# A change to a kernel

A Trainium2 kernel in Tile. Each change is traced through the code before it is run; then its result is given, and at the end why.

## The inputs

From the reference program:

~~~python
D_MODEL = 1024
BATCH = 1
SEQ = 256
DEPTH = 4
DEC_BATCH = 8
DEC_SEQ = 1
PAST_LEN = 2048
PAGE_SIZE = 128
N_MIXERS = 3
N_POOL_LAYERS = (DEPTH + 2) // 3
N_GDN_LAYERS = (DEPTH + 1) // 3
N_RET_LAYERS = DEPTH // 3
POOL_WINDOWS = (2, 4, 8, 16)
N_POOL_GROUPS = len(POOL_WINDOWS)
POOL_GROUP = D_MODEL // N_POOL_GROUPS
POOL_BUF = max(POOL_WINDOWS) - 1
GDN_HEADS = 8
GDN_DK = D_MODEL // GDN_HEADS
GDN_DV = D_MODEL // GDN_HEADS
GDN_CONV = 4
GDN_CONV_CH = GDN_HEADS * (2 * GDN_DK + GDN_DV)
GDN_IN = GDN_CONV_CH + GDN_HEADS * GDN_DV + 2 * GDN_HEADS
RET_HEADS = 8
RET_DK = D_MODEL // RET_HEADS
RET_DV = 2 * RET_DK
RET_IN = 2 * RET_HEADS * RET_DK + 2 * RET_HEADS * RET_DV
ROPE_BASE = 10000.0
D_FF = -(-8 * D_MODEL // (3 * 256)) * 256
CHUNK = 64
DN_ALPHA = (2 * DEPTH) ** 0.25
DN_BETA = (8 * DEPTH) ** -0.25
LN_EPS = 1e-5
RMS_EPS = 1e-6
kernel_name = 'hybrid_pool_gdn_retention_decode_step'
F32 = jnp.float32
~~~

The reference program's inputs, by name, type and shape:

~~~text
x_prompt: float32 [1, 256, 1024]
x_sample: float32 [8, 1, 1024]
state_pool: float32 [2, 8, 15, 1024]
state_gdn_conv: float32 [1, 8, 3, 3072]
state_gdn: float32 [1, 8, 8, 128, 128]
state_ret: float32 [1, 8, 8, 128, 256]
pool_w: float32 [2, 4, 256, 256]
pool_scale: float32 [2, 1024]
gdn_w_in: float32 [1, 1024, 4112]
gdn_conv_w: float32 [1, 4, 3072]
gdn_a_log: float32 [1, 8]
gdn_dt_bias: float32 [1, 8]
gdn_norm_g: float32 [1, 128]
gdn_w_out: float32 [1, 1024, 1024]
ret_w_in: float32 [1, 1024, 6144]
ret_w_out: float32 [1, 2048, 1024]
ffn_w13: float32 [4, 1024, 5632]
ffn_w2: float32 [4, 2816, 1024]
ln_g: float32 [4, 2, 1024]
ln_b: float32 [4, 2, 1024]
~~~

## The kernel

This version passes the check below. Parts that the changes do not touch are left out, as marked.

~~~python
import math
from contextlib import ExitStack
import numpy as np
import concourse.bass as bass
import concourse.tile as tile
from concourse import mybir
from concourse.bass import ds
from concourse._compat import with_exitstack
F32 = mybir.dt.float32
F32R = mybir.dt.float32r
AF = mybir.ActivationFunctionType
ALU = mybir.AluOpType
ADD, SUB, MUL, MAX, MIN, POW = ALU.add, ALU.subtract, ALU.mult, ALU.max, ALU.min, ALU.pow
AX = mybir.AxisListType
P = 128
TP = 256
NB = 8
T = TP + NB
KB = 8
DEPTH = 4
FB = 22
H = 8
ALPHA = (2 * DEPTH) ** 0.25
LN_EPS = 1e-5
RMS_EPS = 1e-6
DK = 128
# ... lines 27 to 29 left out
GS = 8
# ... lines 31 to 43 left out
VL, VN = {}, 0
# ... lines 45 to 47 left out
def make_consts():
# ... lines 49 to 80 left out
    sc = DK ** -0.5
    rope[:, 0], rope[:, 1], rope[:, 2], rope[:, 3] = cos2, sin2, cos2 * sc, sin2 * sc
    dec = np.zeros((H, P, 384))
# ... lines 84 to 91 left out
def body(ctx: ExitStack, tc: tile.TileContext, ap):
    nc = tc.nc
    V, S, G, PE = nc.vector, nc.scalar, nc.gpsimd, nc.tensor
    pers = ctx.enter_context(tc.tile_pool(name="pers", bufs=1))
    wp = ctx.enter_context(tc.tile_pool(name="wp", bufs=3))
    lnp = ctx.enter_context(tc.tile_pool(name="lnp", bufs=1))
    pmm = ctx.enter_context(tc.tile_pool(name="pmm", bufs=4, space=bass.MemoryType.PSUM))
    psm = ctx.enter_context(tc.tile_pool(name="psm", bufs=4, space=bass.MemoryType.PSUM))
    drp = ctx.enter_context(tc.tile_pool(name="drp", bufs=2, space=bass.MemoryType.DRAM))
# ... lines 101 to 103 left out
    xh = pers.tile([P, KB, T], F32R, name="xh")
    xl = pers.tile([P, KB, T], F32R, name="xl")
# ... lines 106 to 110 left out
    def W(name, i, n=1):
        o, _ = VL[name]
        return vec[:, o + i:o + i + n]
    ident, U, neg, ones, o1024, o256 = (C(n) for n in ("ident", "u", "neg", "ones", "o1024", "o256"))
    mhalf = pers.tile([P, 24], F32, name="mhalf")
# ... lines 116 to 126 left out
    def nm(s):
        uid[0] += 1
        return f"{s}_{uid[0]}"
    def mm_ps():
        return pmm.tile([P, T + 2], F32, tag="mm", name=nm("mm"))
    def sm_ps(shape):
        return psm.tile(shape, F32, tag="sm", name=nm("sm"))
# ... lines 134 to 142 left out
        raw = wp.tile([P, CW], F32, tag="raw", name=nm("raw"))
# ... lines 144 to 151 left out
    def proj2(src, rh, rl):
        n = rh.shape[2]
        hl = chunk(src)
        p0, p1 = mm_ps(), mm_ps()
        for k in range(KB):
            for e, ps in enumerate((p0, p1)):
                mm3(ps[:, :n], hl[k // 4], (k % 4) * 256 + e * 128, 128, rh[:, k], rl[:, k], k == 0, k == KB - 1)
        return p0, p1
    class LN:
        def __init__(self, idx, defer):
# ... lines 162 to 164 left out
            self.s1 = lnp.tile([P, T], F32, tag="s1", name=nm("s1"))
            self.s2 = lnp.tile([P, T], F32, tag="s2", name=nm("s2"))
            if defer:
                self.zh = pers.tile([P, KB, T + 2], F32R, tag="xz", name=nm("zh"), bufs=2)
                self.zl = pers.tile([P, KB, T + 2], F32R, tag="xz", name=nm("zl"), bufs=2)
# ... lines 170 to 173 left out
        def centre(self, m):
# ... lines 175 to 179 left out
            sq = lnp.tile([P, T], F32, tag="sq", name=nm("sq"), bufs=2)
# ... lines 181 to 203 left out
        def stats(self):
# ... lines 205 to 218 left out
            V.scalar_tensor_tensor(r, t, 1.5, r, ADD, MUL)
            V.tensor_tensor(mr, mr, r, MUL)
            self.r, self.mr = r, mr
            self.ng = lnp.tile([P, KB], F32, tag="ng", name=nm("ng"))
            G.tensor_scalar(self.ng, W("lng", self.idx * 8, 8), -1.0, None, MUL)
        def apply(self, m, split=True):
            u = lnp.tile([P, T], F32, tag="u", name=nm("u"), bufs=2)
            S.activation(u, self.mr, AF.Identity, scale=self.ng[:, m:m + 1], bias=W("lnb", self.idx * 8 + m))
            y = lnp.tile([P, T], F32, tag="y", name=nm("y"), bufs=2)
            V.scalar_tensor_tensor(y, self.d[:, m], self.g(m), self.r, MUL, MUL)
            G.tensor_tensor(x[:, m], y, u, ADD)
            if split:
                S.copy(xh[:, m], x[:, m])
                V.tensor_tensor(xl[:, m], x[:, m], xh[:, m].bitcast(F32), SUB)
        def unfold(self, ps, out, n=P):
            wc = lnp.tile([P, 2], F32, tag="wc", name=nm("wc"), bufs=2)
            S.activation(wc[:n], ps[:n, T:T + 2], AF.Copy)
            V.tensor_scalar(wc[:n, 0:1], wc[:n, 0:1], -1.0, None, MUL)
            u = lnp.tile([P, T], F32, tag="u", name=nm("u"), bufs=2)
            S.activation(u[:n], self.mr[:n], AF.Identity, scale=wc[:n, 0:1], bias=wc[:n, 1:2])
            V.tensor_tensor(out, ps[:n, 0:T], self.r[:n], MUL)
            G.tensor_tensor(out, out, u[:n], ADD)
    def resid(ln, m, ps):
        V.scalar_tensor_tensor(ln.d[:, m], x[:, m], ALPHA, ps, MUL, ADD)
        ln.block(m)
    def ffn(l, pln):
        with tc.tile_pool(name=f"ffn{l}", bufs=1) as fp:
            gh = fp.tile([P, FB, T], F32R, name=nm("gh"))
            gl = fp.tile([P, FB, T], F32R, name=nm("gl"))
            def evac(j, pa, pb):
                s = fp.tile([P, T], F32, tag="s", name=nm("s"), bufs=2)
                S.activation(s, pa, AF.Silu)
                V.tensor_tensor(s, s, pb, MUL)
                S.copy(gh[:, j], s)
                V.tensor_tensor(gl[:, j], s, gh[:, j].bitcast(F32), SUB)
            for j in range(FB):
                if j < ND:
                    pss = proj2(ap["w13"][l, j], pln.zh, pln.zl)
                    if j == 0:
                        pln.stats()
                    ab = [fp.tile([P, T], F32, tag="ab", name=nm("ab"), bufs=4) for _ in range(2)]
                    for e in range(2):
                        pln.unfold(pss[e], ab[e])
                    evac(j, *ab)
                    for m in range(KB * j // ND, KB * (j + 1) // ND):
                        pln.apply(m)
                else:
                    pa, pb = proj2(ap["w13"][l, j], xh, xl)
# ... lines 267 to 280 left out
            if not ln.defer:
                ln.stats()
                for m in range(KB):
                    ln.apply(m, split=False)
# ... lines 285 to 287 left out
    def pool_layer(l, j, _):
        with tc.tile_pool(name=f"pool{l}", bufs=1) as pp:
            st = pp.tile([P, KB, NB, 15], F32, name=nm("st"))
            nc.scalar.dma_start(st, ap["pst"][j])
# ... lines 292 to 294 left out
            ss = pp.tile([P, KB, NB], F32, name=nm("ss"))
            for g in range(4):
                win = 2 << g
                b0 = 2 * g
                V.tensor_reduce(ss[:, b0:b0 + 2], st[:, b0:b0 + 2, :, 16 - win:15], AX.X, ADD)
# ... lines 300 to 305 left out
            for g in range(4):
# ... lines 307 to 309 left out
                src = xb
                for i in range(g + 1):
                    sh = 1 << i
                    dst = pp.tile([P, 2, T], F32, tag=f"s{'g' if g == 3 else ''}", name=nm("sw"), bufs=2)
                    E.tensor_tensor(dst[:, :, sh:TP], src[:, :, sh:TP], src[:, :, 0:TP - sh], ADD)
                    S.copy(dst[:, :, 0:sh], src[:, :, 0:sh])
                    src = dst
                V.tensor_tensor(dst[:, :, TP:T], ss[:, b0:b0 + 2], xb[:, :, TP:T], ADD)
                V.tensor_tensor(dst[:, :, 0:16], dst[:, :, 0:16], co[:, b0:b0 + 2], MUL)
                V.scalar_tensor_tensor(dst, dst, 1.0 / (2 << g), xb, MUL, SUB)
                S.copy(ph[:, b0:b0 + 2], dst)
                V.tensor_tensor(pl[:, b0:b0 + 2], dst, ph[:, b0:b0 + 2].bitcast(F32), SUB)
                S.mul(ax[:, b0:b0 + 2], xb, ALPHA)
                for e in range(2):
                    ps = mm_ps()
                    for kk in range(2):
                        mm3(ps[:, 0:T], hl[g // 2], (g % 2) * 512 + kk * 256 + e * 128, 128, ph[:, b0 + kk], pl[:, b0 + kk], kk == 0, kk == 1)
                    m = b0 + e
                    V.scalar_tensor_tensor(ln.d[:, m], ps[:, 0:T], W("psc", j * 8 + m), ax[:, m], MUL, ADD)
                    ln.block(m)
            npt = pp.tile([P, KB, NB, 15], F32, name=nm("npt"))
            G.tensor_copy(npt[:, :, :, 0:14], st[:, :, :, 1:15])
            G.tensor_copy(npt[:, :, :, 14], x[:, :, TP:T])
            nc.scalar.dma_start(ap["pool_s"][j], npt)
            npp = pp.tile([P, KB, 15], F32, name=nm("npp"))
            G.tensor_copy(npp, x[:, :, TP - 15:TP])
            nc.scalar.dma_start(ap["pool_p"][j], npp)
            return ln
    def out_proj2(src, nk, o, ln, ms):
        hl = chunk(src)
        pss = [mm_ps() for _ in ms]
        for k in range(nk):
            for e, ps in enumerate(pss):
                t = k * len(ms) + e
# ... lines 344 to 357 stand in the diff
        nc.scalar.dma_start(wba, ap["gba"])
        cs = gp.tile([P, 24, 3, NB], F32, name="cs")
        nc.scalar.dma_start(cs, ap["gcs"])
        lev = gp.tile([P, 7, P], F32, name="lev")
        nc.scalar.dma_start(lev, ap["lev"])
        kd = [gp.tile([P, NB * 40], F32, name=f"kd{i}") for i in range(2)]
        for t in kd:
            G.memset(t, 0.0)
        pre = gp.tile([P, 24, NB], F32, name="pre")
        ptmp = gp.tile([P, 24, NB], F32, name="ptmp")
        cw = vec[:, VL["cw"][0]:VL["cw"][0] + 96].rearrange("p (b j) -> p b j", j=4)
        for j in range(3):
            dst = pre if j == 0 else ptmp
            G.tensor_tensor(dst, cs[:, :, j], cw[:, :, j:j + 1].to_broadcast([P, 24, NB]), MUL)
            if j:
                G.tensor_tensor(pre, pre, ptmp, ADD)
        cvp = gp.tile([P, 24, 3], F32, name="cvp")
        for j in range(2):
            G.tensor_copy(cs[:, :, j], cs[:, :, j + 1])
        def conv(ps, blk, dst):
            w = lambda j: W("cw", blk * 4 + j)
            S.activation(dst[:, 0:TP], ps[:, 0:TP], AF.Copy, scale=w(3))
            V.scalar_tensor_tensor(dst[:, TP:T], ps[:, TP:T], w(3), pre[:, blk], MUL, ADD)
            for j in (2, 1, 0):
                o = 3 - j
                V.scalar_tensor_tensor(dst[:, o:TP], ps[:, 0:TP - o], w(j), dst[:, o:TP], MUL, ADD)
# ... lines 384 to 406 stand in the diff
            mm3(psb[:16], (bh, bl), k * 16, 16, pln.zh[:, k], pln.zl[:, k], k == 0, k == KB - 1)
        pln.stats()
        baf = gp.tile([16, T], F32, tag="ab", name="baf", bufs=2)
        pln.unfold(psb, baf, 16)
        pst = sm_ps([P, 3, 16])
        ba = gp.tile([P, 3, 16], F32, name="ba")
        V.memset(ba, 0.0)
        for t in range(3):
            n = P if t < 2 else NB
            PE.transpose(pst[:n, t], baf[:, t * P:t * P + n], ident[:16, :16])
        V.tensor_copy(ba[:, 0:2], pst[:, 0:2])
        V.tensor_copy(ba[:NB, 2], pst[:NB, 2])
        bc = lambda a: a.unsqueeze(1).to_broadcast([P, 3, 8])
        def gt(name):
            return gp.tile([P, 3, 8], F32, name=name)
        g, s, s2, po = (gt(n) for n in ("g", "gs", "gs2", "gpo"))
        ex = gp.tile([P, 3, 16], F32, name="ex")
        rc = gp.tile([P, 3, 16], F32, name="rc")
        beta, e = rc[:, :, 0:8], ex[:, :, 8:16]
        G.tensor_tensor(g, ba[:, :, 8:16], bc(W("dtb", 0, 8)), ADD)
        G.tensor_scalar(ex[:, :, 0:8], ba[:, :, 0:8], -1.0, None, MUL)
        V.scalar_tensor_tensor(e, g, -1.0, g, MUL, MIN)
        S.activation(ex, ex, AF.Exp)
        G.tensor_scalar(rc[:, :, 0:8], ex[:, :, 0:8], 1.0, None, ADD)
        G.tensor_scalar(rc[:, :, 8:16], e, 2.0, None, ADD)
        V.reciprocal(rc, rc)
        G.tensor_tensor(s, rc[:, :, 8:16], e, MUL)
        G.tensor_tensor(s2, s, s, MUL)
        G.tensor_scalar(po, s2, 1.0 / 15, 1.0 / 13, MUL, ADD)
        for c in (11, 9, 7, 5, 3, 1):
            G.tensor_tensor(po, po, s2, MUL)
            G.tensor_scalar(po, po, 1.0 / c, None, ADD)
# ... lines 439 to 441 left out
        G.tensor_tensor(g, po, g, ADD)
        ea = gp.tile([P, 8], F32, name="ea")
# ... lines 444 to 446 left out
        psg = sm_ps([P, 4, 8])
        for t in range(2):
            PE.matmul(psg[:, t], U, g[:, t], start=True, stop=True)
            PE.matmul(psg[:, 2 + t], ones, g[:, t], start=True, stop=True)
        gc = gp.tile([P, 2, 8], F32, name="gc")
        V.tensor_copy(gc, psg[:, 0:2])
        dec = pers.tile([P, 8, 2, P], F32, tag="d", name="dec")
        for hh in range(4):
            pr = sm_ps([P, 2, 2, P])
            for h in range(2):
                for c in range(2):
                    hd = 2 * hh + h
                    PE.transpose(pr[:, h, c], gc[:, c, hd:hd + 1].to_broadcast([P, P]), ident)
                    V.scalar_tensor_tensor(dec[:, hd, c], pr[:, h, c], gc[:, c, hd:hd + 1], neg, SUB, MIN)
            S.activation(dec[:, 2 * hh:2 * hh + 2], dec[:, 2 * hh:2 * hh + 2], AF.Exp)
        egc, egk = gt("egc"), gt("egk")
        egl = gp.tile([P, 8], F32, name="egl")
        V.tensor_tensor(egk[:, 0:2], psg[:, 2:4], gc, SUB)
        S.activation(egk[:, 0:2], egk[:, 0:2], AF.Exp)
        S.activation(egl, psg[:, 3], AF.Exp)
        S.activation(egc[:, 0:2], gc, AF.Exp)
        S.activation(egc[:NB, 2], g[:NB, 2], AF.Exp)
        zb = gp.tile([P, 1], F32, name="zb")
        V.tensor_scalar(zb, dec[:, 7, 1, 127:128], 0.0, None, MUL)
        gdg = gp.tile([NB, NB, 8], F32, name="gdg")
        V.tensor_tensor(gdg, egc[:NB, 2].unsqueeze(1).to_broadcast([NB, NB, 8]),
                        ident[:NB, :NB].unsqueeze(2).to_broadcast([NB, NB, 8]), MUL)
        pse = sm_ps([P, NB, 8])
        PE.matmul(pse.rearrange("p b h -> p (b h)"), ones[:NB], gdg.rearrange("p b h -> p (b h)"), start=True, stop=True)
# ... lines 476 to 584 stand in the diff
                return lm
            lm = level(0)
# ... lines 587 to 628 stand in the diff
            yield
            ps1 = sm_ps([P, 2, P])
# ... lines 631 to 636 stand in the diff
                PE.matmul(pv1[:, h], nwk[:, h], s1[:, h], start=False, stop=True)
            S.copy(v1, pv1)
            yield
            po_ = sm_ps([P, 2, 2, P])
            for h in range(2):
                PE.matmul(po_[:, h, 0], at[:, h, 0], u0[:, h], start=True, stop=True)
            for h in range(2):
# ... lines 644 to 706 stand in the diff
            out_proj2(ap["gwo"][c], KB, lambda k: (oht[0][:, k], oht[1][:, k]), ln, (2 * c, 2 * c + 1))
        return ln
    def ret_layer(l, pln):
        rp = ctx2.enter_context(tc.tile_pool(name="ret", bufs=1))
        rope = rp.tile([P, 4, T], F32, name="rope")
        nc.scalar.dma_start(rope, ap["rope"])
        qd = [rp.tile([P, NB * 8], F32, name=f"qd{i}") for i in range(2)]
        for t in qd:
            G.memset(t, 0.0)
        zeta = C("zeta").rearrange("p (c h) -> p c h", c=2)
        oht = {}
        def qkv(h):
            pss = proj2(ap["rwi"][3 * h], *((pln.zh, pln.zl) if h == 0 else (xh, xl)))
            if h == 0:
                pln.stats()
                for q in range(2):
                    ab = rp.tile([P, T], F32, tag="ab", name=nm("ab"), bufs=2)
                    pln.unfold(pss[q], ab)
                    pss = pss[:q] + (ab,) + pss[q + 1:]
                for m in range(4):
                    pln.apply(m)
            qk = rp.tile([P, 2, T], F32, tag="qk", name=nm("qk"), bufs=2)
            for q in range(2):
                sw = rp.tile([P, T], F32, tag="sw", name=nm("sw"), bufs=2)
                S.copy(sw[0:64], pss[q][64:128, 0:T])
                S.copy(sw[64:128], pss[q][0:64, 0:T])
                V.tensor_tensor(qk[:, q], pss[q][:, 0:T], rope[:, 2 * q], MUL)
                G.tensor_tensor(sw, sw, rope[:, 2 * q + 1], MUL)
                V.tensor_tensor(qk[:, q], qk[:, q], sw, ADD)
            pvs = proj2(ap["rwi"][3 * h + 1], *((pln.zh, pln.zl) if h == 0 else (xh, xl)))
            vt = rp.tile([P, 2, T], F32, tag="vt", name=nm("vt"), bufs=2)
            for e in range(2):
                if h == 0:
                    pln.unfold(pvs[e], vt[:, e])
                else:
                    S.copy(vt[:, e], pvs[e][:, 0:T])
            if h == 0:
                for m in range(4, KB):
                    pln.apply(m)
            return qk, vt
        def chain(h, qk, vt):
# ... lines 748 to 750 left out
            st = rp.tile([P, NB, 256], F32, tag="st", name=nm("st"), bufs=2)
            nc.scalar.dma_start(st, ap["rst"][h])
            psc = sm_ps([P, 384])
            PE.matmul(psc[:, 0:TP], qk[:, 1, 0:P], qk[:, 0, 0:TP], start=True, stop=True)
            PE.matmul(psc[:, TP:384], qk[:, 1, P:TP], qk[:, 0, P:TP], start=True, stop=True)
            pt = rp.tile([P, 384], F32, tag="pt", name=nm("pt"), bufs=2)
            V.tensor_tensor(pt, psc, dt, MUL)
            pv = sm_ps([P, 2, 256])
            for c in range(2):
                for e in range(2):
                    PE.transpose(pv[:, c, e * P:(e + 1) * P], vt[:, e, c * P:(c + 1) * P], ident)
            v = rp.tile([P, 2, 256], F32, tag="v", name=nm("v"), bufs=2)
            S.copy(v, pv)
            pk = sm_ps([P, 2, P])
            for c in range(2):
                PE.transpose(pk[:, c], qk[:, 1, c * P:(c + 1) * P], ident)
            kz = rp.tile([P, 2, P], F32, tag="kz", name=nm("kz"), bufs=2)
            V.tensor_tensor(kz, pk, zeta[:, :, h:h + 1].to_broadcast([P, 2, P]), MUL)
            po = sm_ps([P, 2, 256])
            PE.matmul(po[:, 0], pt[:, 0:P], v[:, 0], start=True, stop=True)
            PE.matmul(po[:, 1], pt[:, P:TP], v[:, 0], start=True, stop=False)
            PE.matmul(po[:, 1], pt[:, TP:384], v[:, 1], start=False, stop=True)
            pst = sm_ps([P, 256])
# ... lines 774 to 776 left out
            S.copy(sp, pst)
            nc.sync.dma_start(ap["ret_p"][h], sp)
            pvs = sm_ps([P, 256])
            for e in range(2):
                PE.transpose(pvs[:NB, e * P:(e + 1) * P], vt[:, e, TP:T], ident)
            vs = rp.tile([NB, 256], F32, tag="vs", name=nm("vs"), bufs=2)
            S.copy(vs, pvs[:NB])
            qp = rp.tile([P, NB], F32, tag="qp", name=nm("qp"), bufs=2)
            V.tensor_tensor(qp, qk[:, 0, TP:T], qk[:, 1, TP:T], MUL)
            pqd = sm_ps([P, 1])
            PE.matmul(pqd[:NB], qp, ones[:, 0:1], start=True, stop=True)
            qs = rp.tile([NB, 1], F32, tag="qs", name=nm("qs"), bufs=2)
            V.tensor_copy(qs, pqd[:NB])
            qdt = qd[h % 2]
            V.tensor_scalar(qdt[:, ds(0, NB, 9)], qk[:, 0, TP:T], gam, None, MUL)
            pos = sm_ps([P, 256])
            for b in range(NB):
                PE.matmul(pos[:NB], qdt[:, b * 8:(b + 1) * 8], st[:, b], start=(b == 0), stop=(b == NB - 1))
            os_ = rp.tile([NB, 256], F32, tag="os", name=nm("os"), bufs=5)
            V.scalar_tensor_tensor(os_, vs, qs, pos[:NB], MUL, ADD)
            vd = drp.tile([NB, 256], F32, tag="vd", name=nm("vd"))
            nc.scalar.dma_start(vd, vs)
            S.mul(st, st, gam)
            for half in range(2):
                vbc = rp.tile([P, 4, 256], F32, tag="vbc", name=nm("vbc"), bufs=1)
                nc.scalar.dma_start(vbc, vd[4 * half:4 * half + 4].rearrange("b e -> (b e)").partition_broadcast(P).rearrange("p (b e) -> p b e", b=4))
                for b in range(4):
                    bb = 4 * half + b
                    V.scalar_tensor_tensor(st[:, bb], vbc[:, b], qk[:, 1, TP + bb:TP + bb + 1], st[:, bb], MUL, ADD)
            nc.sync.dma_start(ap["ret_s"][h], st)
            mv = rp.tile([P, 3, 2], F32, tag="mv", name=nm("mv"), bufs=2)
            V.memset(mv[:, 2], 1.0)
            for t in range(3):
                n = P if t < 2 else NB
                bs = rp.tile([P, 6], F32, tag="bs", name=nm("bs"), bufs=3)
                V.bn_stats(bs[:n], po[:, t] if t < 2 else os_)
                V.bn_aggr(mv[:n, t], bs[:n])
            rr = rp.tile([P, 3], F32, tag="rr", name=nm("rr"), bufs=2)
            G.tensor_scalar(rr, mv[:, :, 1], LN_EPS, None, ADD)
            G.tensor_tensor(rr, rr, mhalf[:, 0:3], POW)
            on = rp.tile([P, 2, 256], F32, tag="on", name=nm("on"), bufs=5)
            ons = os_
            for t in range(2):
                V.tensor_scalar(on[:, t], po[:, t], mv[:, t, 0:1], rr[:, t:t + 1], SUB, MUL)
            V.tensor_scalar(ons, os_, mv[:NB, 2, 0:1], rr[:NB, 2:3], SUB, MUL)
            return on, ons
        def fin(h, on, ons):
            pss = proj2(ap["rwi"][3 * h + 2], xh, xl)
            if not oht:
                for n in ("h", "l"):
                    oht[n] = pers.tile([P, H, T], F32R, tag="xz", name="ro" + n, bufs=2), rp.tile([P, H, T], F32R, name="rq" + n)
            for e in range(2):
                sz = rp.tile([P, T], F32, tag="sz", name=nm("sz"), bufs=2)
                S.activation(sz, pss[e][:, 0:T], AF.Silu)
                pt = sm_ps([P, T])
                for c in range(2):
                    PE.transpose(pt[:, c * P:(c + 1) * P], on[:, c, e * P:(e + 1) * P], ident)
                PE.transpose(pt[:, TP:T], ons[:, e * P:(e + 1) * P], ident[:NB, :NB])
                V.tensor_tensor(sz, sz, pt, MUL)
                oh, ol = rot(2 * h + e)
                S.copy(oh, sz)
                V.tensor_tensor(ol, sz, oh.bitcast(F32), SUB)
        def rot(k):
            return oht["h"][k // 8][:, k % 8], oht["l"][k // 8][:, k % 8]
        res = {}
# ... lines 842 to 908 left out
def unpack(r):
# ... lines 910 to 914 left out
    gp = np.asarray(r["gdn_p"])[None, None]
    gs = np.asarray(r["gdn_s"]).transpose(2, 0, 1, 3)[None]
    rp = np.asarray(r["ret_p"])[None, None]
    rs = np.asarray(r["ret_s"]).transpose(2, 0, 1, 3)[None]
# ... lines 919 to 935 left out
~~~

## The check

Each version is built for the chip and then run in the instruction-level simulator with its race detector on. The run must end, and the outputs must be finite and agree with the reference within bounds. A version can fail by a data race, a semaphore race, a deadlock, NaN or inf, wrong values, a read of memory that it has not written, or a refusal by the build. The simulator fills memory that was never written with NaN and refuses most reads of bytes that still belong to an earlier tile. Tile gives a tile its slot at its first write; tiles of one tag take their slots in the order in which the code first writes them, while other ready work may be reordered; a deadlock over slots is found when the kernel is built.

## Change 1, to the kernel above

~~~diff
--- before.py
+++ after.py
@@ -344,14 +344,11 @@
                 mm3(ps[:, 0:T], hl[t // 8], (t % 8) * 128, 128, *o(k), k == 0, k == nk - 1)
         for m, ps in zip(ms, pss):
             resid(ln, m, ps[:, 0:T])
-    def interleave(a, b, n):
+    def turns(*gens):
+        gens = list(gens)
         done = object()
-        ra = True
-        while ra or n > 0:
-            if ra:
-                ra = next(a, done) is not done
-            if n > 0:
-                n = n - 1 if next(b, done) is not done else 0
+        while gens:
+            gens = [g for g in gens if next(g, done) is not done]
     def gdn_layer(l, pln):
         gp = ctx2.enter_context(tc.tile_pool(name="gdn", bufs=1))
         wba = gp.tile([P, 128], F32, name="wba")
@@ -384,23 +381,22 @@
             S.copy(cvp[:, blk], ps[:, TP - 3:TP])
             S.copy(cs[:, blk, 2], ps[:, TP:T])
             S.activation(dst, dst, AF.Silu, bias=zb)
-        def qkv(p):
-            qk = gp.tile([P, 2, 2, T], F32, tag="qk", name=nm("qk"), bufs=2)
-            vt = gp.tile([P, 2, T], F32, tag="vt", name=nm("vt"), bufs=2)
-            for kind in range(3):
-                dfr = p == 0 and kind < 2
-                pss = proj2(ap["gwi"][4 * p + kind], *((pln.zh, pln.zl) if dfr else (xh, xl)))
-                for h in range(2):
-                    dst = vt[:, h] if kind == 2 else qk[:, h, 1 - kind]
-                    src = pss[h]
-                    if dfr:
-                        src = gp.tile([P, T], F32, tag="ab", name=nm("ab"), bufs=2)
-                        pln.unfold(pss[h], src)
-                    conv(src, kind * 8 + 2 * p + h, dst)
+        kt = gp.tile([P, H, T], F32, name="kt")
+        qt, vt = {}, {}
+        def proj(kind, p, dfr=False):
+            if kind == 1:
+                dst = [kt[:, 2 * p + h] for h in range(2)]
+            else:
+                t = gp.tile([P, 2, T], F32, tag=f"qv{kind}", name=nm("qv"), bufs=2)
+                (qt, None, vt)[kind][p] = t
+                dst = [t[:, h] for h in range(2)]
+            pss = proj2(ap["gwi"][4 * p + kind], *((pln.zh, pln.zl) if dfr else (xh, xl)))
+            for h in range(2):
+                src = pss[h]
                 if dfr:
-                    for m in range(4 * kind, 4 * kind + 4):
-                        pln.apply(m)
-            return qk, vt
+                    src = gp.tile([P, T], F32, tag="ab", name=nm("ab"), bufs=2)
+                    pln.unfold(pss[h], src)
+                conv(src, kind * 8 + 2 * p + h, dst[h])
         bh, bl = split(wba, 128, gp, "ba")
         psb = mm_ps()
         for k in range(KB):
@@ -476,109 +472,51 @@
         egs = gp.tile([P, NB, 8], F32, name="egs")
         V.tensor_copy(egs, pse)
         oht = []
-        def chain(p, qk, vt):
+        hc = [(h, c) for h in range(2) for c in range(2)]
+        idb = ident.unsqueeze(1).unsqueeze(1).to_broadcast([P, 2, 2, P])
+        rks, rqs, brs, kgs, kbs, vbs, ats, tts, oss = ({} for _ in range(9))
+        later = []
+        def tile4(tag, bufs=1):
+            return gp.tile([P, 2, 2, P], F32, tag=tag, name=nm(tag), bufs=bufs)
+        def ct(tag, bufs=2):
+            return gp.tile([P, 2, 3], F32, tag=tag, name=nm(tag), bufs=bufs)
+        def hsl(a, p):
+            return a[:, :, 2 * p:2 * p + 2].rearrange("p t h -> p h t")
+        def lengths(src, tag):
+            pk, pks = sm_ps([P, 2, 2, P]), sm_ps([P, 2, P])
+            ssq = ct(tag, 4)
+            V.memset(ssq[:, :, 2], 1.0)
+            for h in range(2):
+                for c in range(2):
+                    PE.transpose(pk[:, h, c], src[h][:, c * P:(c + 1) * P], ident)
+            for h in range(2):
+                PE.transpose(pks[:NB, h], src[h][:, TP:T], ident)
+            for h in range(2):
+                jk = gp.tile([P, P], F32, tag="junk", name=nm("junk"), bufs=2)
+                for c in range(2):
+                    S.activation(jk, pk[:, h, c], AF.Square, accum_out=ssq[:, h, c:c + 1])
+                S.activation(jk[:NB], pks[:NB, h], AF.Square, accum_out=ssq[:NB, h, 2:3])
+            G.tensor_scalar(ssq, ssq, RMS_EPS, None, ADD)
+            G.tensor_tensor(ssq, ssq, mhalf[:, 0:6].rearrange("p (a b) -> p a b", a=2), POW)
+            return ssq
+        def inverse(p):
             h0 = 2 * p
-            def tile4(tag, bufs=1):
-                return gp.tile([P, 2, 2, P], F32, tag=tag, name=nm(tag), bufs=bufs)
-            def ct(tag):
-                return gp.tile([P, 2, 3], F32, tag=tag, name=nm(tag), bufs=2)
-            hsl = lambda a: a[:, :, h0:h0 + 2].rearrange("p t h -> p h t")
-            rs = []
-            pks = sm_ps([P, 2, 2, P])
-            for q in range(2):
-                pk = sm_ps([P, 2, 2, P])
-                ssq = ct(f"ss{q}")
-                V.memset(ssq[:, :, 2], 1.0)
-                for h in range(2):
-                    for c in range(2):
-                        PE.transpose(pk[:, h, c], qk[:, h, q, c * P:(c + 1) * P], ident)
-                    PE.transpose(pks[:NB, q, h], qk[:, h, q, TP:T], ident)
-                for h in range(2):
-                    jk = gp.tile([P, P], F32, tag="junk", name=nm("junk"), bufs=2)
-                    for c in range(2):
-                        S.activation(jk, pk[:, h, c], AF.Square, accum_out=ssq[:, h, c:c + 1])
-                    S.activation(jk[:NB], pks[:NB, q, h], AF.Square, accum_out=ssq[:NB, h, 2:3])
-                G.tensor_scalar(ssq, ssq, RMS_EPS, None, ADD)
-                G.tensor_tensor(ssq, ssq, mhalf[:, 0:6].rearrange("p (a b) -> p a b", a=2), POW)
-                rs.append(ssq)
-                if q == 0:
-                    rk = ssq
-                    br, skg, skb = ct("br"), ct("skg"), ct("skb")
-                    V.tensor_tensor(br, rk, hsl(beta), MUL)
-                    V.tensor_tensor(skg[:, :, 0:2], rk[:, :, 0:2], hsl(egk)[:, :, 0:2], MUL)
-                    V.tensor_tensor(skb[:, :, 0:2], br[:, :, 0:2], hsl(egc)[:, :, 0:2], MUL)
-                    kg = tile4("kg", 2)
-                    kb1 = lnp.tile([P, 2, P], F32, tag="sq", name=nm("kb1"), bufs=2)
-                    V.tensor_tensor(kg, pk, skg[:, :, 0:2].unsqueeze(3).to_broadcast([P, 2, 2, P]), MUL)
-                    for h in range(2):
-                        S.mul(kb1[:, h], pk[:, h, 1], skb[:, h, 1:2])
-            rk, rq = rs
-            pv = sm_ps([P, 2, 2, P])
-            for h in range(2):
-                for c in range(2):
-                    PE.transpose(pv[:, h, c], vt[:, h, c * P:(c + 1) * P], ident)
-            vb = tile4("vb", 2)
-            V.tensor_tensor(vb, pv, hsl(beta)[:, :, 0:2].unsqueeze(3).to_broadcast([P, 2, 2, P]), MUL)
+            rk = rks[p] = lengths([kt[:, h0 + h] for h in range(2)], "rk")
+            br = brs[p] = ct("br", 4)
+            G.tensor_tensor(br, rk, hsl(beta, p), MUL)
             yield
-            lt, at = tile4("lt", 2), tile4("at", 2)
+            lt = tile4("lt", 2)
             pr = sm_ps([P, 2, 2, P])
-            for h in range(2):
-                for c in range(2):
-                    PE.transpose(pr[:, h, c], br[:, h, c:c + 1].to_broadcast([P, P]), ident)
+            for h, c in hc:
+                PE.transpose(pr[:, h, c], br[:, h, c:c + 1].to_broadcast([P, P]), ident)
             V.tensor_tensor(lt, dec[:, h0:h0 + 2], pr, MUL)
-            for h in range(2):
-                pkk = sm_ps([P, 2, 2, P])
-                for c in range(2):
-                    PE.matmul(pkk[:, c], qk[:, h, 0, c * P:(c + 1) * P], qk[:, h, :, c * P:(c + 1) * P], start=True, stop=True)
-                for c in range(2):
-                    rj = rk[:, h, c:c + 1]
-                    V.scalar_tensor_tensor(lt[:, h, c], pkk[:, c, 0], rj, lt[:, h, c], MUL, MUL)
-                    V.scalar_tensor_tensor(at[:, h, c], pkk[:, c, 1], rj, dec[:, h0 + h, c], MUL, MUL)
+            pkk = sm_ps([P, 2, 2, P])
+            for h, c in hc:
+                kc = kt[:, h0 + h, c * P:(c + 1) * P]
+                PE.matmul(pkk[:, h, c], kc, kc, start=True, stop=True)
+            for h, c in hc:
+                V.scalar_tensor_tensor(lt[:, h, c], pkk[:, h, c], rk[:, h, c:c + 1], lt[:, h, c], MUL, MUL)
             yield
-            os_ = gp.tile([NB, 2, P], F32, tag="os", name=nm("os"), bufs=4)
-            pvs = sm_ps([P, 2, P])
-            pqd = sm_ps([P, 2])
-            qp = gp.tile([P, 2, NB], F32, tag="qp", name=nm("qp"), bufs=2)
-            V.tensor_tensor(qp, qk[:, :, 0, TP:T], qk[:, :, 1, TP:T], MUL)
-            for h in range(2):
-                PE.transpose(pvs[:NB, h], vt[:, h, TP:T], ident)
-            for h in range(2):
-                PE.matmul(pqd[:NB, h:h + 1], qp[:, h], ones[:, 0:1], start=True, stop=True)
-            vs = gp.tile([NB, 2, P], F32, tag="vs", name=nm("vs"), bufs=1)
-            S.copy(vs, pvs[:NB])
-            sc = gp.tile([NB, 2, 2], F32, tag="sc", name=nm("sc"), bufs=2)
-            V.scalar_tensor_tensor(sc[:, :, 0], egc[:NB, 2, h0:h0 + 2], -1.0, rk[:NB, :, 2], MUL, MUL)
-            V.tensor_tensor(sc[:, :, 1], pqd[:NB], rk[:NB, :, 2], MUL)
-            vn = gp.tile([NB, 2, P], F32, tag="vn", name=nm("vn"), bufs=1)
-            ks = gp.tile([P, 2, NB], F32, tag="ks", name=nm("ks"), bufs=2)
-            V.tensor_copy(ks, qk[:, :, 0, TP:T])
-            vd = drp.tile([2, NB, P], F32, tag="vd", name=nm("vd"))
-            for h in range(2):
-                yield
-                hd = h0 + h
-                st = gp.tile([P, NB, P], F32, tag="st", name=nm("st"), bufs=2)
-                nc.scalar.dma_start(st, ap["gst"][hd])
-                kdt = kd[h]
-                V.tensor_copy(kdt[:, ds(0, NB, 41)], qk[:, h, 0, TP:T])
-                V.tensor_copy(kdt[:, ds(32, NB, 41)], qk[:, h, 1, TP:T])
-                pss = sm_ps([P, P])
-                for b in range(NB):
-                    PE.matmul(pss[:40], kdt[:, b * 40:(b + 1) * 40], st[:, b], start=(b == 0), stop=(b == NB - 1))
-                V.scalar_tensor_tensor(vn[:, h], pss[:NB], sc[:, h, 0:1], vs[:, h], MUL, ADD)
-                V.tensor_scalar(vn[:, h], vn[:, h], beta[:NB, 2, hd:hd + 1], None, MUL)
-                V.tensor_scalar(os_[:, h], pss[32:32 + NB], egc[:NB, 2, hd:hd + 1], None, MUL)
-                V.scalar_tensor_tensor(os_[:, h], vn[:, h], sc[:, h, 1:2], os_[:, h], MUL, ADD)
-                V.tensor_scalar(vs[:, h], vn[:, h], rk[:NB, h, 2:3], None, MUL)
-                nc.scalar.dma_start(vd[h], vs[:, h])
-                vbc = gp.tile([P, NB, P], F32, tag="vbc", name=nm("vbc"), bufs=1)
-                nc.scalar.dma_start(vbc, vd[h].rearrange("b e -> (b e)").partition_broadcast(P).rearrange("p (b e) -> p b e", b=NB))
-                G.tensor_tensor(st, st, egs[:, :, hd:hd + 1].to_broadcast([P, NB, P]), MUL)
-                for b in range(NB):
-                    V.scalar_tensor_tensor(st[:, b], vbc[:, b], ks[:, h, b:b + 1], st[:, b], MUL, ADD)
-                nc.sync.dma_start(ap["gdn_s"][hd], st)
-            yield
-            hc = [(h, c) for h in range(2) for c in range(2)]
-            idb = ident.unsqueeze(1).unsqueeze(1).to_broadcast([P, 2, 2, P])
             def level(lv):
                 lm = tile4("lm", 2)
                 G.tensor_tensor(lm, lt, lev[:, lv].unsqueeze(1).unsqueeze(1).to_broadcast([P, 2, 2, P]), MUL)
@@ -587,42 +525,120 @@
             px = sm_ps([P, 2, 2, P])
             for h, c in hc:
                 PE.transpose(px[:, h, c], lm[:, h, c], ident)
-            tb, tt = tile4("tb", 2), tile4("tt", 2)
+            tb, tt = tile4("tb", 2), tile4("tt", 4)
             V.tensor_tensor(tb, px, idb, ADD)
             G.tensor_tensor(tt, lm, idb, ADD)
             for lv in range(1, 7):
+                lm = level(lv)
                 yield
-                lm = level(lv)
                 px = sm_ps([P, 2, 2, P])
                 for h, c in hc:
                     PE.matmul(px[:, h, c], lm[:, h, c], tb[:, h, c], start=True, stop=True)
                 xs = tile4("xs", 2)
                 S.copy(xs, px)
+                yield
                 py = sm_ps([P, 2, 2, P])
                 if lv < 6:
                     for h, c in hc:
                         PE.matmul(py[:, h, c], tt[:, h, c], xs[:, h, c], start=True, stop=True)
-                    ntb = tile4("tb", 2)
-                    V.tensor_tensor(ntb, py, tb, ADD)
-                    tb = ntb
+                    V.tensor_tensor(tb, py, tb, ADD)
+                    yield
                     pz = sm_ps([P, 2, 2, P])
                     for h, c in hc:
                         PE.transpose(pz[:, h, c], tb[:, h, c], ident)
-                    tt = tile4("tt", 2)
                     S.copy(tt, pz)
                 else:
                     for h, c in hc:
                         PE.matmul(py[:, h, c], xs[:, h, c], tt[:, h, c], start=True, stop=True)
-                    ntt = tile4("tt", 2)
-                    V.tensor_tensor(ntt, py, tt, ADD)
-                    tt = ntt
+                    V.tensor_tensor(tt, py, tt, ADD)
+            tts[p] = tt
+        def operands(p):
+            h0 = 2 * p
+            q, v, rk, br = qt[p], vt[p], rks[p], brs[p]
+            skg, skb = ct("skg"), ct("skb")
+            G.tensor_tensor(skg[:, :, 0:2], rk[:, :, 0:2], hsl(egk, p)[:, :, 0:2], MUL)
+            G.tensor_tensor(skb[:, :, 0:2], br[:, :, 0:2], hsl(egc, p)[:, :, 0:2], MUL)
+            pk = sm_ps([P, 2, 2, P])
+            for h, c in hc:
+                PE.transpose(pk[:, h, c], kt[:, h0 + h, c * P:(c + 1) * P], ident)
+            kg = kgs[p] = tile4("kg", 2)
+            kb = kbs[p] = lnp.tile([P, 2, P], F32, tag="sq", name=nm("kb1"), bufs=2)
+            V.tensor_tensor(kg, pk, skg[:, :, 0:2].unsqueeze(3).to_broadcast([P, 2, 2, P]), MUL)
+            for h in range(2):
+                S.mul(kb[:, h], pk[:, h, 1], skb[:, h, 1:2])
             yield
-            t2 = lambda tag: lnp.tile([P, 2, P], F32, tag=tag, name=nm(tag))
+            pv = sm_ps([P, 2, 2, P])
+            for h, c in hc:
+                PE.transpose(pv[:, h, c], v[:, h, c * P:(c + 1) * P], ident)
+            vb = vbs[p] = tile4("vb", 2)
+            V.tensor_tensor(vb, pv, hsl(beta, p)[:, :, 0:2].unsqueeze(3).to_broadcast([P, 2, 2, P]), MUL)
+            yield
+            at = ats[p] = tile4("at", 2)
+            pqk = sm_ps([P, 2, 2, P])
+            for h, c in hc:
+                PE.matmul(pqk[:, h, c], kt[:, h0 + h, c * P:(c + 1) * P], q[:, h, c * P:(c + 1) * P], start=True, stop=True)
+            for h, c in hc:
+                V.scalar_tensor_tensor(at[:, h, c], pqk[:, h, c], rk[:, h, c:c + 1], dec[:, h0 + h, c], MUL, MUL)
+            yield
+            rqs[p] = lengths([q[:, h] for h in range(2)], "rq")
+        def sample(p):
+            h0 = 2 * p
+            q, v, rk = qt[p], vt[p], rks[p]
+            os_ = oss[p] = gp.tile([NB, 2, P], F32, tag="os", name=nm("os"), bufs=4)
+            st = pers.tile([P, 2, NB, P], F32, tag="xz", name=nm("st"), bufs=2)
+            nc.scalar.dma_start(st, ap["gst"][h0:h0 + 2].rearrange("h d b e -> d h b e"))
+            pvs = sm_ps([P, 2, P])
+            pqd = sm_ps([P, 2])
+            qp = gp.tile([P, 2, NB], F32, tag="qp", name=nm("qp"), bufs=2)
+            V.tensor_tensor(qp, kt[:, h0:h0 + 2, TP:T], q[:, :, TP:T], MUL)
+            for h in range(2):
+                PE.transpose(pvs[:NB, h], v[:, h, TP:T], ident)
+            for h in range(2):
+                PE.matmul(pqd[:NB, h:h + 1], qp[:, h], ones[:, 0:1], start=True, stop=True)
+            vs = gp.tile([NB, 2, P], F32, tag="vs", name=nm("vs"), bufs=1)
+            S.copy(vs, pvs[:NB])
+            sc = gp.tile([NB, 2, 2], F32, tag="sc", name=nm("sc"), bufs=2)
+            V.scalar_tensor_tensor(sc[:, :, 0], egc[:NB, 2, h0:h0 + 2], -1.0, rk[:NB, :, 2], MUL, MUL)
+            V.tensor_tensor(sc[:, :, 1], pqd[:NB], rk[:NB, :, 2], MUL)
+            vn = gp.tile([NB, 2, P], F32, tag="vn", name=nm("vn"), bufs=1)
+            vd = drp.tile([2, NB, P], F32, tag="vd", name=nm("vd"))
+            for h in range(2):
+                yield
+                hd = h0 + h
+                kdt = kd[h]
+                G.tensor_copy(kdt[:, ds(0, NB, 41)], kt[:, hd, TP:T])
+                G.tensor_copy(kdt[:, ds(32, NB, 41)], q[:, h, TP:T])
+                pss = sm_ps([P, P])
+                for b in range(NB):
+                    PE.matmul(pss[:40], kdt[:, b * 40:(b + 1) * 40], st[:, h, b], start=(b == 0), stop=(b == NB - 1))
+                V.scalar_tensor_tensor(vn[:, h], pss[:NB], sc[:, h, 0:1], vs[:, h], MUL, ADD)
+                V.tensor_scalar(vn[:, h], vn[:, h], beta[:NB, 2, hd:hd + 1], None, MUL)
+                V.tensor_scalar(os_[:, h], pss[32:32 + NB], egc[:NB, 2, hd:hd + 1], None, MUL)
+                V.scalar_tensor_tensor(os_[:, h], vn[:, h], sc[:, h, 1:2], os_[:, h], MUL, ADD)
+                V.tensor_scalar(vs[:, h], vn[:, h], rk[:NB, h, 2:3], None, MUL)
+                nc.scalar.dma_start(vd[h], vs[:, h])
+                later.append((hd, st[:, h], vd[h]))
+        def updates():
+            while later:
+                hd, st, vd = later.pop(0)
+                vbc = gp.tile([P, NB, P], F32, tag="vbc", name=nm("vbc"), bufs=1)
+                nc.scalar.dma_start(vbc, vd.rearrange("b e -> (b e)").partition_broadcast(P).rearrange("p (b e) -> p b e", b=NB))
+                G.tensor_tensor(st, st, egs[:, :, hd:hd + 1].to_broadcast([P, NB, P]), MUL)
+                for b in range(NB):
+                    V.scalar_tensor_tensor(st[:, b], vbc[:, b], kt[:, hd, TP + b:TP + b + 1], st[:, b], MUL, ADD)
+                nc.sync.dma_start(ap["gdn_s"][hd], st)
+        def outputs(p):
+            h0 = 2 * p
+            q, tt, vb, at, kg, kb = qt[p], tts[p], vbs[p], ats[p], kgs[p], kbs[p]
+            if p % 2 == 0:
+                t2 = lambda tag: lnp.tile([P, 2, P], F32, tag=tag, name=nm(tag))
+            else:
+                t2 = lambda tag: gp.tile([P, 2, P], F32, tag="ab" if tag[0] == "s" else "odd" + tag, name=nm(tag), bufs=2 if tag[0] == "s" else 1)
             pu = sm_ps([P, 4, P])
             for h in range(2):
                 PE.matmul(pu[:, h], tt[:, h, 0], vb[:, h, 0], start=True, stop=True)
             for h in range(2):
-                PE.matmul(pu[:, 2 + h], kb1[:, h], tt[:, h, 1], start=True, stop=True)
+                PE.matmul(pu[:, 2 + h], kb[:, h], tt[:, h, 1], start=True, stop=True)
             u0, nwk, s1, v1 = t2("s1"), t2("s2"), t2("c"), t2("t")
             S.copy(u0, pu[:, 0:2])
             V.tensor_scalar(nwk, pu[:, 2:4], -1.0, None, MUL)
@@ -631,6 +647,7 @@
             for h in range(2):
                 PE.matmul(ps1[:, h], kg[:, h, 0], u0[:, h], start=True, stop=True)
             V.tensor_copy(s1, ps1)
+            yield
             pv1 = sm_ps([P, 2, P])
             for h in range(2):
                 PE.matmul(pv1[:, h], tt[:, h, 1], vb[:, h, 1], start=True, stop=False)
@@ -644,63 +661,81 @@
                 PE.matmul(po_[:, h, 1], at[:, h, 1], v1[:, h], start=True, stop=True)
             pob = sm_ps([P, 4, P])
             for h in range(2):
-                PE.matmul(pob[:, h], qk[:, h, 1, P:2 * P], s1[:, h], start=True, stop=True)
+                PE.matmul(pob[:, h], q[:, h, P:2 * P], s1[:, h], start=True, stop=True)
             for h in range(2):
                 PE.matmul(pob[:, 2 + h], kg[:, h, 1], v1[:, h], start=True, stop=True)
-            yield
             o = tile4("o", 4)
             S.copy(o, po_)
             sn = t2("vv")
             for h in range(2):
                 V.scalar_tensor_tensor(o[:, h, 1], pob[:, h], egc[:, 1, h0 + h:h0 + h + 1], o[:, h, 1], MUL, ADD)
+            for h in range(2):
                 V.scalar_tensor_tensor(sn[:, h], s1[:, h], egl[:, h0 + h:h0 + h + 1], pob[:, 2 + h], MUL, ADD)
             nc.sync.dma_start(ap["gdn_p"][h0:h0 + 2].rearrange("h d e -> d h e"), sn)
             yield
+            os_, rq = oss[p], rqs[p]
             ms = ct("ms")
             V.memset(ms[:, :, 2], 1.0)
-            osq = tile4("xs", 2)
-            S.activation(osq, o, AF.Square)
-            V.tensor_reduce(ms[:, :, 0:2], osq, AX.X, ADD)
             for h in range(2):
                 jk = gp.tile([P, P], F32, tag="junk", name=nm("junk"), bufs=2)
+                for c in range(2):
+                    S.activation(jk, o[:, h, c], AF.Square, accum_out=ms[:, h, c:c + 1])
                 S.activation(jk[:NB], os_[:, h], AF.Square, accum_out=ms[:NB, h, 2:3])
             c2 = ct("c2")
-            V.tensor_tensor(c2, rq, rq, MUL)
-            V.tensor_tensor(ms, ms, c2, MUL)
-            V.tensor_scalar(ms, ms, 1.0 / (DK * P), RMS_EPS, MUL, ADD)
+            G.tensor_tensor(c2, rq, rq, MUL)
+            G.tensor_tensor(ms, ms, c2, MUL)
+            G.tensor_scalar(ms, ms, 1.0 / (DK * P), RMS_EPS, MUL, ADD)
             rr = ct("rr")
             G.tensor_tensor(rr, ms, mhalf[:, 0:6].rearrange("p (a b) -> p a b", a=2), POW)
-            V.scalar_tensor_tensor(rr, rr, DK ** -0.5, rq, MUL, MUL)
+            G.tensor_tensor(rr, rr, rq, MUL)
+            G.tensor_scalar(rr, rr, DK ** -0.5, None, MUL)
             V.tensor_tensor(o, o, rr[:, :, 0:2].unsqueeze(3).to_broadcast([P, 2, 2, P]), MUL)
             V.tensor_tensor(os_, os_, rr[:NB, :, 2].unsqueeze(2).to_broadcast([NB, 2, P]), MUL)
-            res[p] = o, os_
-        def fin(p, on, ons):
-            pss = proj2(ap["gwi"][4 * p + 3], xh, xl)
+            yield
             if not oht:
                 oht.append(pers.tile([P, H, T], F32R, tag="xz", name="oh", bufs=2))
                 oht.append(pers.tile([P, H, T], F32R, tag="xz", name="ol", bufs=2))
             oh, ol = oht
             for h in range(2):
-                sz = lnp.tile([P, T], F32, tag=("u", "y")[h], name=nm("sz"), bufs=2)
-                S.activation(sz, pss[h][:, 0:T], AF.Silu)
                 pt = sm_ps([P, T])
                 for c in range(2):
-                    PE.transpose(pt[:, c * P:(c + 1) * P], on[:, h, c], ident)
-                PE.transpose(pt[:, TP:T], ons[:, h], ident[:NB, :NB])
+                    PE.transpose(pt[:, c * P:(c + 1) * P], o[:, h, c], ident)
+                PE.transpose(pt[:, TP:T], os_[:, h], ident[:NB, :NB])
+                sz = szs[h0 + h]
                 V.scalar_tensor_tensor(sz, pt, W("ng", 0), sz, MUL, MUL)
-                S.copy(oh[:, 2 * p + h], sz)
-                V.tensor_tensor(ol[:, 2 * p + h], sz, oh[:, 2 * p + h].bitcast(F32), SUB)
-        res = {}
-        prev = iter(())
+                S.copy(oh[:, h0 + h], sz)
+                V.tensor_tensor(ol[:, h0 + h], sz, oh[:, h0 + h].bitcast(F32), SUB)
+        szs = {}
+        def gate(p):
+            pss = proj2(ap["gwi"][4 * p + 3], xh, xl)
+            for h in range(2):
+                sz = szs[2 * p + h] = lnp.tile([P, T], F32, tag=("u", "y")[h], name=nm("sz"), bufs=2)
+                S.activation(sz, pss[h][:, 0:T], AF.Silu)
         for p in range(4):
-            cur = chain(p, *qkv(p))
-            interleave(prev, cur, GS)
-            prev = cur
-        interleave(prev, iter(()), 99)
+            proj(1, p, p < 3)
+            if p < 3:
+                for m in range(KB * p // 3, KB * (p + 1) // 3):
+                    pln.apply(m)
+        def seq(*gens):
+            for g in gens:
+                yield from g
+        turns(inverse(0), inverse(1))
+        for p in range(2):
+            proj(0, p)
+            proj(2, p)
+        gate(0)
+        gate(1)
+        turns(inverse(2), inverse(3), seq(operands(0), sample(0), operands(1), sample(1), outputs(0), outputs(1)))
+        for p in range(2, 4):
+            proj(0, p)
+            proj(2, p)
+        updates()
+        gate(2)
+        gate(3)
+        turns(seq(operands(2), sample(2), outputs(2)), seq(operands(3), sample(3), outputs(3)))
+        updates()
         nc.sync.dma_start(ap["conv_p"], cvp)
         nc.sync.dma_start(ap["conv_s"], cs)
-        for p in range(4):
-            fin(p, *res[p])
         ln = LN(l * 2, True)
         tc.keep_in_program_order(S.preload_act_table_set("natural_log_exp_and_others"))
         for c in range(4):
~~~

### Trace

1. Hunks in order.
   - `interleave` is replaced by `turns`, a round robin over generators.
   - `qkv` becomes `proj(kind, p, dfr)`. It adds `kt` [128,8,264], tags `qv0`/`qv2` with two slots, and dicts `qt`, `vt`.
   - `chain` is split into `lengths`, `inverse`, `operands`, `sample`, `updates` and `outputs`. `fin` becomes `gate` plus the tail of `outputs`.
   - `lm = level(lv)` moves ahead of a `yield`. `tb` and `tt` are now updated in place, and `tt` gets four slots.
   - `sample` takes its state tile `st` from `pers` under tag `xz`, `bufs=2`. Formerly it was `gp` tag `st`.
   - The `st` updates move to `updates()`, through the list `later`.
   - `oh`, `ol` (also `pers`, tag `xz`) are first touched inside `outputs`. Formerly this was in `fin`, after all chains.
   - Several small products move from Vector to GpSimd. `o` squares use `accum_out`.
   - The driver is new: inverses 0 and 1, projections, gates, a mixed `turns`, `updates`, a second `turns`, `updates`.

2. `turns`: does it end every generator? `gens = [g for g in gens if next(g, done) is not done]` drops each finished one, and the loop ends when the list is empty. For `turns(inverse(0), inverse(1))`, trip 1 runs both up to the first `yield` and the last trip drops both. Closed.

3. `proj`: who writes `kt`, `qt` and `vt` before their reads? `proj(1, p, p < 3)` for p = 0..3 writes `kt[:, 0:8]` through `conv`, before any `inverse`. `proj(0, p)` and `proj(2, p)` for p = 0, 1 precede `operands(0)`. For p = 2, 3 they precede `operands(2)`. In `(qt, None, vt)[kind][p] = t`, kind 0 picks `qt` and kind 2 picks `vt`. `pln.apply` runs over m ranges 0..1, 2..4 and 5..7, so all of `xh`, `xl` is written before `proj(1, 3)` reads them. Those bytes are covered.

4. GpSimd operands: `br`, `skg`, `skb`, `c2`, `ms`, `rr` and the `kdt` copies have only SBUF operands. The Trainium skill (the PSUM page) says GpSimd cannot touch PSUM, and none of these names a PSUM tile. `ds(32, NB, 41)` ends at 32 + 7·41 = 319 in a 320-wide `kdt`, inside. For `kdt`, the hold between successive pairs is a tile dependency that Tile draws. Legal.

5. `inverse` slots. `lm` has two slots. With two inverses in flight, the first creates lm(0) and reads it in the transposes and in `G.tensor_tensor(tt, lm, idb, ADD)`, then creates lm(1) before yielding. The second does the same. Each later `lm` takes the slot of a tile whose last reader is earlier in code order. `tt` has four slots for pairs 0..3, each kept until its `outputs`, and `tb` has two slots with in-place adds. For `lt`, pair 2's tile follows pair 0's last `level`, which was issued in the first `turns`. Nothing hangs here.

6. `gate` slots: `sz` uses tags `u`, `y` with two slots each. Gates 0 and 1 fill them; gates 2 and 3 follow `outputs(0)` and `outputs(1)` in code, whose tails are the last readers of the old ones. That is fine provided those tails can run, which depends on `oh`.

7. Space: `kt` adds 8·264·4 = 8448 bytes per partition and the old `qk` (two slots of 4224) gives back 8448. `qv0` adds 4224, `qv2` equals the old `vt`, the old `st` gives back 8192, `tt` adds 4096 and the three `odd…` tags add 3072. Net growth from these is about 3.1 KiB, small scalars aside. The total cannot be formed, as the constants and vector tiles are left out. An `xz` slot holds `[P, KB, T + 2]` = 8·266·4 = 8512 bytes; the new `st` needs 2·8·128·4 = 8192. It fits a slot.

8. Now the order of first writes in `pers` tag `xz`, two slots, within this layer.
   - `zh`, `zl` of `pln` hold both at entry. Their last readers are `psb` and `proj(1, 0..2)`, all before `sample`.
   - `sample(0)`: `nc.scalar.dma_start(st, ap["gst"][h0:h0 + 2]...)` takes slot A as st0.
   - `sample(1)`: st1 takes slot B.
   - `outputs(0)`: `S.copy(oh[:, h0 + h], sz)` and the write to `ol` are the first writes of `oh` and `ol`.
   - `sample(2)`: st2. `sample(3)`: st3. Then `ln = LN(l * 2, True)` wants its own `zh`, `zl`.

9. Question: can `oh` and `ol` get slots in the first mixed `turns`? st0 and st1 are still to be read and written by `updates()`, which comes later in code: `later.append((hd, st[:, h], vd[h]))` and then `G.tensor_tensor(st, st, ...)`, the Vector adds and `nc.sync.dma_start(ap["gdn_s"][hd], st)`. So `oh` must wait for work that the code writes after it. That work needs only `vd`, `egs`, `kt` and the single `vbc` slot, none depending on `oh`. Ready work may be reordered, so this point alone does not prove a cycle. It stays open as a possible stall.

10. Question: can st2 get a slot? Suppose step 9 resolves, with `updates()` done and A and B passing to `oh` and `ol`. When are those released? Their last readers are in `out_proj2(ap["gwo"][c], KB, lambda k: (oht[0][:, k], oht[1][:, k]), ln, ...)`, which reads all k = 0..7. `oh[:, 4]` to `oh[:, 7]` are written only in `outputs(2)` and `outputs(3)`.
    - `outputs(2)` writes `oh[:, 4]` from `sz` after `pt`, and `pt` includes `PE.transpose(pt[:, TP:T], os_[:, h], ...)`.
    - `os_` is `oss[2]`, written in `sample(2)` by `V.tensor_scalar(os_[:, h], pss[32:32 + NB], ...)`.
    - That `pss` comes from `PE.matmul(pss[:40], kdt[...], st[:, h, b], ...)`, which reads st2.
    - st2's load needs A or B, held by `oh` and `ol`.

    So st2 waits on the release of `oh` or `ol`, which waits on `out_proj2`, which waits on `oh[:, 4]`, which waits on `os_`, which waits on st2. The cycle is closed.

11. Can the order be different, with st2 first-written ahead of `oh`? Tiles of one tag are first written in code order: `oh` and `ol` in `outputs(0)`, st2 in the later `turns`. Even if `updates` frees A and B early, `oh` and `ol` take them first. `later` holds only slices and opens no third slot. In this layer every declaration of the tag (`zh`, `zl`, `st`, `oh`, `ol`) says `bufs=2`. In the old code `st` had its own tag in `gp`, and `oh`, `ol` were asked for only after the chains, so `xz` had no such competitor. Reordering does not remove the cycle.

12. Remaining places. PSUM tiles in `lengths` are [P,2,2,P] = 2048 bytes, one bank, and `pks` has half of one. `ssq[:, :, 2]` is memset before the accumulator writes to rows 0..7, so the power reads written data. `cs`, `cvp` receive all 24 blocks (kinds 0..2, p 0..3) before their stores. No earlier refusal shows in the printed lines.

13. Weighing: the cycle of step 10 holds on any schedule and is met while slots are allotted at build, before any data check. The forecast is a deadlock over the two `xz` slots, with st2 unable to obtain one from `oh` and `ol`; the stall of step 9 may surface first but falls in the same class.

Verdict before the run: it deadlocks (chance of passing: 4 in 100).

### Result

The version deadlocked.

~~~text
DeadlockException: Deadlock detected!
Tile ng_1241_8605 (needed by I-8606, InstTensorScalarPtr from kernel.py::223) is waiting for a slot of tag 'ng' of pool 'lnp' (bufs=1); all of that tag's slots are held by ng_939_6172.
Tile st_814_5434 (needed by I-5435, InstDMACopy from kernel.py::589) is waiting for a slot of tag 'xz' of pool 'pers' (bufs=2); all of that tag's slots are held by oh_4700, ol_4701.
Tile vs_832_5482 (needed by I-5483, InstTensorCopy from kernel.py::599) is waiting for a slot of tag 'vs' of pool 'gdn' (bufs=1); all of that tag's slots are held by vs_818_5444.
Tile raw_951_6209 (needed by I-6210, InstDMACopy from kernel.py::144) is waiting for a slot of tag 'raw' of pool 'wp' (bufs=3); all of that tag's slots are held by raw_906_5925, raw_915_6005, raw_926_6091.
Tile mm_911_5939 (needed by I-5941, InstMatmult from kernel.py::149) is waiting for a slot of tag 'mm' of pool 'pmm' (bufs=4); all of that tag's slots are held by mm_890_5775, mm_891_5776, mm_902_5859, mm_903_5860.
Tile h_909_5933 (needed by I-5935, InstTensorCopy from kernel.py::139) is waiting for a slot of tag 'wh' of pool 'wp' (bufs=3); all of that tag's slots are held by h_888_5769, h_900_5853, h_907_5927.
If the tiles on a line above must be live at the same time, raise bufs= for their tag or give some of them another tag.
  line 967, in kernel: with tile.TileContext(nc, **TC_KW) as tc:
~~~

## Trying a fix

Step 10's cycle: `st_814_5434` is `sample(2)`'s state load, and `oh_4700` and `ol_4701` hold both `xz` slots. The `ng`, `vs`, `raw`, `mm` and `wh` lines are waiters behind it. The repair must place both tiles' first writes after the last `st`, without added space.

~~~diff
--- before.py
+++ after.py
@@ -692,5 +692,9 @@
             V.tensor_tensor(o, o, rr[:, :, 0:2].unsqueeze(3).to_broadcast([P, 2, 2, P]), MUL)
             V.tensor_tensor(os_, os_, rr[:NB, :, 2].unsqueeze(2).to_broadcast([NB, 2, P]), MUL)
-            yield
+            res[p] = o, os_
+        res = {}
+        def fin(p):
+            h0 = 2 * p
+            o, os_ = res[p]
             if not oht:
                 oht.append(pers.tile([P, H, T], F32R, tag="xz", name="oh", bufs=2))
@@ -731,8 +735,11 @@
             proj(2, p)
         updates()
-        gate(2)
-        gate(3)
         turns(seq(operands(2), sample(2), outputs(2)), seq(operands(3), sample(3), outputs(3)))
         updates()
+        for p in range(2):
+            fin(p)
+            gate(p + 2)
+        for p in range(2, 4):
+            fin(p)
         nc.sync.dma_start(ap["conv_p"], cvp)
         nc.sync.dma_start(ap["conv_s"], cs)
~~~

The `xz` order becomes st0, st1, st2, st3, `oh`, `ol`; each `updates()` frees two slots before the next pair. `o` and `os` have four slots, enough to wait for `fin`. Gates 2 and 3 move behind `fin(0)` and `fin(1)`, so two `u` and two `y` slots suffice. No tile is added. The remaining risk is a race or wrong value that the deadlock hid; none shows in the printed lines. Chance of passing: 82 in 100.

The patched version passed the check.

The run shows that the new `xz` order builds without a deadlock; the patched version was not run on a chip. It cures the fault and keeps the change's split, but gives up `gate(2)` and `gate(3)` ahead of the second `turns`, and the output tails inside both. Placing both first writes after the last `st` is one way and not the only one: where space may be added, a separate tag for `st` with two slots would also break this cycle, for 2·8192 = 16384 bytes per partition that no run has shown to fit.

## Why change 1 failed

The rule that decides the case is Tile's: tiles of one tag are first written in code order, and a slot passes on only after its holder's last use. If the last use of every holder of a tag's slots needs a tile queued behind them on that tag, none of them can ever release. One such holder alone is not enough, since the queued tile may take another slot. The cycle itself comes from the code. Before the change, `st` had its own tag in `gp`, and `oh` and `ol` came after all the chains.

On a chip. The build stops while the instructions are being ordered, so no program exists and nothing reaches a chip.

The trace in hindsight. The forecast was right, and for the right cause. Steps 8, 10 and 11 decided it and hold. Step 9's doubt is settled: `oh` and `ol` did get their slots, so the stall lay at the later state tile, as step 10 found. Step 7 left the space total open, since lines are left out; the patched version adds no tile and passed, so space was no second fault there.

To carry over. When a tile is moved to a tag that others share, or a first write on such a tag is moved, list that tag's first writes in code order and check that each tile can get a slot from some holder whose last use depends neither on that tile nor on one queued after it.
